# A change to a kernel

A Trainium2 kernel in raw Bass. Each change is traced through the code before it is run; then its result is given, and at the end why.

## The inputs

From the reference program:

~~~python
D_MODEL = 1024
BATCH = 1
SEQ = 512
DEPTH = 2
DEC_BATCH = 8
DEC_SEQ = 4
PAST_LEN = 2048
PAGE_SIZE = 128
HEAD_DIM = 64
NSA_W = D_MODEL // 2
GM_W = D_MODEL // 4
POOL_W = D_MODEL // 4
MIX_W = NSA_W + GM_W + POOL_W
N_HEADS = NSA_W // HEAD_DIM
N_KV_HEADS = 2
GROUP = N_HEADS // N_KV_HEADS
CMP_STRIDE = 16
CMP_LEN = 2 * CMP_STRIDE
CMP_HID = HEAD_DIM
SLC_BLOCK = 64
SLC_TOPK = 16
WINDOW = 512
WIN_QB = 128
SLC_QC = 32
FORCE_SCORE = 1.0e4
ROPE_THETA = 10000.0
SCALE = HEAD_DIM ** -0.5
GM_HEADS = GM_W // HEAD_DIM
GM_CHUNK = 128
POOL_GROUPS = 4
POOL_GW = POOL_W // POOL_GROUPS
POOL_WINDOWS = (2, 4, 8, 16)
POOL_HIST = max(POOL_WINDOWS) - 1
D_FF = 256 * ((8 * D_MODEL // 3 + 255) // 256)
ALPHA = (2 * DEPTH) ** 0.25
BETA = (8 * DEPTH) ** -0.25
LN_EPS = 1e-5
Q_W = N_HEADS * HEAD_DIM
KV_W = 2 * N_KV_HEADS * HEAD_DIM
GATE_W = 3 * N_HEADS
N_IN = SPLITS[-1] + POOL_W
kernel_name = 'nsa_gmlp_pool_hybrid_step'
~~~

The reference program's inputs, by name, type and shape:

~~~text
x_prompt: float32 [1, 512, 1024]
x_sample: float32 [8, 4, 1024]
cache_kv_cmp: float32 [2, 160, 128, 2, 2, 64]
cache_kv_slc: float32 [2, 160, 128, 2, 2, 64]
state_kv_win: float32 [2, 8, 512, 2, 2, 64]
state_pool: float32 [2, 8, 15, 256]
page_table: int32 [8, 16]
ln_g: float32 [2, 3, 1024]
ln_b: float32 [2, 3, 1024]
ffn_w_in: float32 [2, 2, 1024, 5632]
ffn_w_out: float32 [2, 2, 2816, 1024]
w_in: float32 [2, 1024, 2072]
w_o: float32 [2, 1024, 1024]
cmp_pe: float32 [2, 2, 32, 64]
cmp_w1: float32 [2, 2, 32, 64, 64]
cmp_w2: float32 [2, 2, 64, 64]
gm_ln_g: float32 [2, 256]
gm_ln_b: float32 [2, 256]
gm_ws: float32 [2, 4, 128, 128]
gm_b: float32 [2, 4, 128]
pool_w: float32 [2, 4, 64, 64]
pool_scale: float32 [2, 256]
~~~

## The kernel

This version passes the check below. Parts that the changes do not touch are left out, as marked.

~~~python
import numpy as np
import concourse.bass as bass
from concourse import mybir
from contextlib import ExitStack
F32 = mybir.dt.float32
FR = mybir.dt.float32r
BF16 = mybir.dt.bfloat16
I32 = mybir.dt.int32
ACT = mybir.ActivationFunctionType
ALU = mybir.AluOpType
X = mybir.AxisListType.X
ds = bass.ds
P = 128
DEPTH, D, DFF = 2, 1024, 2816
TP, B, TS = 512, 8, 4
NS = B * TS
T = TP + NS
TH = T // 2
KD, KF = D // P, DFF // P
# ... lines 20 to 23 left out
CW, NCH = 352, 6
PJW = CW * NCH
C_KV, C_GT, C_U, C_V, C_P = 512, 1280, 1304, 1560, 1816
NT = TP // P
ROWS = [P] * NT + [NS]
# ... lines 29 to 46 left out
NC_S, NC_P = PAST // 16 - 1, TP // 16 - 1
NTOP = 13
WINS = (2, 4, 8, 16)
NWI, NWO, NCR = 50, 22, 18
NW0 = NWI // 2 - 2
# ... lines 52 to 57 stand in the diff
_at = 0
for _n, _w in (("cos", 5 * 32), ("sin", 5 * 32), ("ident", P), ("ones", P), ("cadd", 4 * 31),
               ("wadd", TS), ("nadd", 2 * NS), ("headm", 24), ("selmap", 32), ("band", 4 * 143), ("band0", 4 * 16),
               ("bandh", 4 * 32), ("bandn", 4 * 32), ("tril", P), ("trils", 32), ("idx", 30), ("eps", 1)):
    CONST[_n] = (_at, _w)
# ... lines 63 to 66 left out
for _n, _w in (("ln", 48), ("gmgb", 512), ("ws", 512), ("gmb", 4), ("wss", 128), ("gmbs", 4), ("pw", 256),
# ... lines 68 to 71 left out
def at(l, per_layer, n):
    return l * per_layer + n
def loads_0(l, s):
    return at(l, NW0, s // 2 + 1 - (s > 2) - (s > KF + 8))
def tile_of(u):
    return NT - 1 - u // 16
def step(l, steps, name):
    return at(l, len(steps), steps.index(name) + 1)
def build(nc, x_in, wi, wo, cmp_t, slc_k, slc_v, win_k, win_v, win_rows, hist_rows, table, par, consts, tri,
# ... lines 81 to 83 left out
    sem = lambda n: ctx.enter_context(nc.semaphore(n))
    with ctx:
        x = sb("x", [P, KD, T])
        N_R, N_Q, N_K, N_C = KD * T, 4 * TP, 2 * TP, 2 * 4096
        at_m = -(-nc.sbuf_base // 32) * 32
        N_KC, N_VC = B * NC_S, B * P
        AT_KC = N_R + N_Q + N_K + N_C + P - NS
        M = sb("M", [P, AT_KC + max(N_KC + N_VC, 4 * T)])
# ... lines 92 to 97 left out
        H = sb("H", [P, KF * T])
# ... lines 99 to 101 left out
        XS = N_R + N_Q + N_K + N_C - 2 * KD * T
        kcT = M[:, AT_KC:AT_KC + N_KC].rearrange("p (b n) -> p b n", b=B)
        vc = M[:, AT_KC + N_KC:AT_KC + N_KC + N_VC].rearrange("p (b n) -> p b n", b=B)
        over = nc.alloc_sbuf_tensor_at
        wi_hi = over("wi_hi", [P, 2, 16, P], FR, offset=at_m)
        wo_hi = [over("wo_hi%d" % p, [P, KF * P], FR, offset=at_m + 4 * (XS - (p + 1) * KF * P)) for p in range(2)]
        KH = (4, 6, KF)
        h_hi = [over("h_hi%d" % n, [P, b - a, T], FR, offset=at_m + 4 * o)
                for n, (a, b, o) in enumerate(((0, KH[0], AT_KC), (KH[0], KH[1], 0), (KH[1], KH[2], XS)))]
        h_lo = over("h_lo", [P, KF, T], FR, offset=at_h)
        wi_lo = over("wi_lo", [P, 2, 16, P], FR, offset=at_wi)
        wm_hi = over("wm_hi", [P, 2, 16, P], FR, offset=at_wo)
        wi_first = over("wi_first", [P, 16, P], FR, offset=at_m + 4 * (XS - KF * P))
        third_raw = WO[:, 0, 0:2048].rearrange("p (k n) -> p k n", k=16)
        third_lo = over("third_lo", [P, 16, P], FR, offset=at_wo)
        wo_lo = over("wo_lo", [P, 2, KF * P], FR, offset=at_wo)
        xs_flat = over("xs", [P, 2 * KD * T + P - NS], FR, offset=at_m + 4 * XS)
        xs = xs_flat[:, 0:2 * KD * T].rearrange("p (a k t) -> p a k t", a=2, k=KD)
        Qblk = sb("Qblk", [P, B, 2, TS, 4])
        hidb = sb("hidb", [HD, 4, 2, P])
        Z = sb("Z", [P, 3264])
# ... lines 123 to 128 left out
        PS = ctx.enter_context(nc.psum_tensor("PS", [P, 8, 512], F32))
        cat = R[:, :].rearrange("p (k t) -> p k t", k=KD)
        h = H[:, :].rearrange("p (k t) -> p k t", k=KF)
        pj = H[:, 0:5 * PJW].rearrange("p (t c) -> p t c", t=5)
# ... lines 133 to 136 left out
        sil = Z[:, 0:2 * T].rearrange("p (a h t) -> p a h t", a=2, h=2)
        sq = Z[:, 0:T]
        mu, rs = Z[:, 2 * T:3 * T], Z[:, 3 * T:4 * T]
        ysum, qsum = Z[:, 4 * T:5 * T], Z[:, 5 * T:6 * T]
        WOF = WO[:, :, :].rearrange("p a n -> p (a n)")
        pbuf = WOF[:, 0:3 * TP].rearrange("p (a n) -> p a n", a=3)
# ... lines 143 to 146 left out
        ptbuf = WOF[:, 3 * TP:7 * TP].rearrange("p (a c n) -> p a c n", a=2, c=NT)
# ... lines 148 to 168 left out
        pooled = Z[:, 0:2 * T].rearrange("p (a t) -> p a t", a=2)
# ... lines 170 to 192 left out
        wi_done, wo_done, cr_freed = sem("wi_done"), sem("wo_done"), sem("cr_freed")
        sil_ready, gu_freed = sem("sil_ready"), sem("gu_freed")
        y_ready, y_added, sq_ready = sem("y_ready"), sem("y_added"), sem("sq_ready")
        sums_ready, stats_ready, var_ready, std_ready = (sem("sums_ready"), sem("stats_ready"), sem("var_ready"),
# ... lines 197 to 202 stand in the diff
        pe_ready, peb_ready = sem("pe_ready"), sem("peb_ready")
        cm_ready, cm_freed, hp_ready, hid_ready = sem("cm_ready"), sem("cm_freed"), sem("hp_ready"), sem("hid_ready")
        w2_ready, kc_ready = sem("w2_ready"), sem("kc_ready")
        sm_pe, sm_dve, sm_act, sm_toact = sem("sm_pe"), sem("sm_dve"), sem("sm_act"), sem("sm_toact")
# ... lines 207 to 223 left out
        x_split, first_split = sem("x_split"), sem("first_split")
        half_ready, hi_ready, wo_early = sem("half_ready"), sem("hi_ready"), sem("wo_early")
        waited = sem("waited")
        def own(eng):
            eng.sem_inc(waited, 1)
        block = ctx.enter_context(nc.Block())
        @block.sync
        def _(sp):
            def load_wi(l, s, p):
                sp.wait_ge(wi_done, at(l, NWI, s + 1))
                sp.dma_start(WI[:, p, :, :], wi[ds(l * NWI + s, 1), :, :].rearrange("o p (k n) -> p (o k) n", k=16)
                             ).then_inc(wi_full[p], 16)
            def load_third(l, s):
                sp.dma_start(third_raw, wi[ds(l * NWI + s, 1), :, :].rearrange("o p (k n) -> p (o k) n", k=16)
                             ).then_inc(third_full, 16)
            def load_wo(l, s, p):
                sp.wait_ge(wo_done, at(l, NWO, s + 1))
                sp.dma_start(WO[:, p, :], wo[ds(l * NWO + s, 1), :, :].rearrange("o p n -> p (o n)")
# ... lines 242 to 267 left out
            sp.dma_start(x[:, :, TH:T], x_in[:, :, TH:T]).then_inc(x_late, 16)
# ... lines 269 to 275 left out
            with sp.Fori(0, DEPTH) as l:
# ... lines 277 to 293 left out
                sp.wait_ge(wo_done, at(l, NWO, KD + NCH + 2))
# ... lines 295 to 328 left out
            for a in range(2):
                sp.wait_ge(x_ready, NX * DEPTH - 2 * KD + KD * (a + 1) + 1)
# ... lines 331 to 336 left out
        def _(pool):
# ... lines 338 to 340 left out
            pool.drain()
            nc.gpsimd.tensor_tensor(xs_flat[:, 2 * KD * T:2 * KD * T + P - NS], pad, pad, ALU.subtract)
            pool.drain().then_inc(set_up, 1)
            def low_wo(n, p):
                pool.wait_ge(wo_rounded, n)
                nc.gpsimd.tensor_tensor(wo_lo[:, p, :], WO[:, p, :], wo_hi[p][:, :].bitcast(F32),
                                        ALU.subtract).then_inc(wo_split, 1)
            def load_groups(l, first, src, a):
                for h in range(2):
                    pool.wait_ge(cr_freed, at(l, NCR, first + 1 + 2 * a + h))
                    own(pool)
                    with pool.Fori(2, 4) as j:
                        pages = nc.values_load_multi_w_load_instructions(
                            pt_sb[0:1, ds(4 * NPG * a + NPG * j + LOT * h, LOT)], engines=[mybir.EngineType.Pool],
                            min_val=0, max_val=NPHYS - 1)[1]
                        for n, page in enumerate(pages):
                            pool.dma_start(CR[:, h, ds((LOT * j + n) * P, P)],
                                           src[ds(l * NPHYS + page, 1), :, :].rearrange("o p n -> p (o n)")
                                           ).then_inc(cr_late[h], 16)
            pool.wait_ge(tab_loaded, 16)
            own(pool)
            with pool.Fori(0, DEPTH) as l:
                pool.wait_ge(x_ready, at(l, NX, 1))
                own(pool)
                pool.dma_start(PR[:, :], par[ds(l, 1), :, :].rearrange("o p n -> p (o n)")).then_inc(par_loaded, 16)
# ... lines 366 to 372 stand in the diff
                lw = lambda t, n: t[ds(l, 1)].rearrange(n)
                pool.dma_start(lw(o_pool_p, "o s n -> (o s) n"), pj[P - 15:P, NT - 1, C_P:C_P + 256]).then_inc(stored, 16)
                load_groups(l, B, slc_k, 0)
                ops = lw(o_pool_s, "o b s n -> (o b) s n")
                pool.dma_start(ops[:, 0:11, :], lw(hist_rows, "o b s n -> (o b) s n")[:, 4:15, :]).then_inc(stored, 16)
                pool.dma_start(lw(o_pool_s, "o b s n -> (o b) s n")[:, 11:15, :],
                               pj[0:NS, NT, C_P:C_P + 256]).then_inc(stored, 16)
# ... lines 380 to 383 left out
                for i, (op, os) in enumerate(((o_cmp_p, o_cmp_s), (o_slc_p, o_slc_s), (o_win_p, None))):
                    c0 = C_KV + 256 * i
                    pool.dma_start(op[ds(l, 1)].rearrange("o (t p) n -> p (o t) n", p=P),
                                   pj[:, 0:NT, c0:c0 + 256]).then_inc(stored, 16)
                    if os is not None:
                        pool.dma_start(lw(os, "o s n -> (o s) n"), pj[0:NS, NT, c0:c0 + 256]).then_inc(stored, 16)
                    else:
                        pool.dma_start(ows[:, 508:512, :], pj[0:NS, NT, c0:c0 + 256]).then_inc(stored, 16)
                pool.wait_ge(gv_ready, at(l, 1, 1))
                own(pool)
                pool.dma_start(lw(o_gv, "o s n -> (o s) n"), pj[0:NS, NT, C_V:C_V + 256]).then_inc(stored, 16)
# ... lines 395 to 401 left out
                low_wo(at(l, NWR, NCH + 1), 0)
                with pool.Fori(1, KD // 2 - 1) as i:
                    for p in range(2):
                        low_wo(at(l, NWR, NCH + p + 1) + 2 * i, p)
# ... lines 406 to 408 left out
        def _(pe):
            def mm(out, lhsT, rhs, start, stop):
                return nc.tensor.matmul(out, lhsT, rhs, start=start, stop=stop, skip_group_check=True)
# ... lines 412 to 415 left out
            def half(l, p, a, ws, x_at=None, between=None):
                for k in range(KD):
                    if x_at is not None:
                        pe.wait_ge(x_split, at(l, NX, x_at + KD * a + k + 1))
# ... lines 420 to 427 left out
            def first_half(l, f, x_at, between=None):
                pe.wait_ge(first_split, at(l, 2, f + 1))
                pe.wait_ge(gu_freed, at(l, 44, 22 * f + 1))
                own(pe)
                half(l, 0, 0, w_first, x_at, between)
            def ffn_in(l, f, x_at):
                def item(n, p, low=None):
                    ws = (wi_hi[:, p, :, :], wi_lo[:, p, :, :] if low is None else low)
                    pe.wait_ge(wi_split, at(l, 2 * (KF - 1), (KF - 1) * f) + n)
                    pe.wait_ge(gu_freed, at(l, 44, 22 * f + 1) + n)
# ... lines 438 to 448 left out
                pe.wait_ge(gu_freed, at(l, 44, 22 * f + 2))
# ... lines 450 to 459 left out
            def ffn_out_3(l, bo):
# ... lines 461 to 468 left out
                def begin(i, p, halves=False, first=False):
                    if first and p == 0:
                        pe.wait_ge(wo_split, at(l, NWR - 3, NCH - 2 + 1))
                    elif first:
                        pe.wait_ge(wo_early, at(l, 3, 3))
                    elif not halves:
                        pe.wait_ge(wo_split, at(l, NWR - 3, NCH - 2 + p) + 2 * i)
                    pe.wait_ge(y_added, at(l, NY, y0 + p + 1) + 2 * i)
# ... lines 477 to 485 left out
                def last_pair():
# ... lines 487 to 497 left out
                    pe.drain().then_inc(wo_done, 2)
# ... lines 499 to 504 left out
            def ffn_out(l, f, bo, beside):
                y0 = Y_AT[0]
                pe.wait_ge(gu_freed, at(l, 44, 22 * (f + 1) + 2))
                own(pe)
                def product(p, k, a):
                    return mm(PS[:, 2 * p + a, 0:TH], WO[:, p, k * P:(k + 1) * P],
                              h[:, k, a * TH:(a + 1) * TH], k == 0, k == KF - 1)
                def begin(i, p):
                    pe.wait_ge(wo_full[p], 16 * (at(l, NWO // 2 - p, bo // 2 + 1) + i))
                    pe.wait_ge(y_added, at(l, NY, y0 + p + 1) + 2 * i)
                    own(pe)
                def item(i, p, first=False):
# ... lines 517 to 519 left out
                    for k in range(KF):
                        for a in range(2):
                            last = product(p, k, a)
# ... lines 523 to 526 left out
                def last_item(i, p):
                    begin(i, p)
                    beside(i, p, 0)
                    for a in range(2):
                        for k in range(KF):
                            last = product(p, k, a)
# ... lines 533 to 537 left out
                    pe.drain().then_inc(wo_done, 1)
# ... lines 539 to 542 left out
                        item(i, p)
                item(KD // 2 - 1, 0)
                last_item(KD // 2 - 1, 1)
            def ln_stats(l, s, a):
                pe.wait_ge(sums_ready, at(l, 6, 2 * s + a + 1))
# ... lines 548 to 554 stand in the diff
                                 k == 0, k == KD - 1)
                def chunk(i, p, first=False):
                    if first:
                        pe.wait_ge(wo_early, at(l, 3, 2))
# ... lines 559 to 571 stand in the diff
                        pe.wait_ge(x_split, at(l, NX, 2 * KD + KD * a + k + 1))
# ... lines 573 to 579 stand in the diff
                chunk(0, 1, True)
                with pe.Fori(1, NCH // 2) as i:
# ... lines 582 to 588 stand in the diff
                    pe.wait_ge(tr_freed, at(l, 10, u + 1))
                    if u >= 8:
                        own(pe)
                    bank = PS[:, 5 + u % 2, :]
                    if u < 8:
                        for t in range(NT):
                            if u < 4:
                                src = pj[:, t, u * P:(u + 1) * P]
                            else:
                                c0 = (C_KV + 256, C_KV + 512, C_KV, C_KV + 128)[u - 4]
                                src = pj[:, t, c0:c0 + P]
                            last = nc.tensor.transpose(bank[:, t * P:(t + 1) * P], src, ident)
                    elif u == 8:
                        for g in range(4):
                            last = nc.tensor.transpose(bank[:, g * NS:(g + 1) * NS], pj[0:NS, NT, g * P:(g + 1) * P],
                                                       ident[0:NS, 0:NS])
                    else:
                        for i in range(2):
                            last = nc.tensor.transpose(bank[:, i * NS:(i + 1) * NS],
                                                       pj[0:NS, NT, C_KV + 256 * (i + 1):C_KV + 256 * (i + 1) + P],
                                                       ident[0:NS, 0:NS])
                    last.then_inc(tr_ready, 1)
            def hidden(v, prompt=False):
                for j in range(8):
                    for kv in range(2 if prompt else 1):
# ... lines 614 to 620 left out
                        last = mm(out, w1[:, 8 * (v % 2) + j, :], src, j == 0 and kv == 0, j == 7)
                last.then_inc(cm_ready, 1)
            def compressed(base, v, n):
                c, hb = v % 2, hidb[:, 2 + v % 2, :, :]
                pe.wait_ge(hid_ready, base + v + 2)
                pe.wait_ge(kc_ready, base + v + 1)
# ... lines 627 to 633 left out
            def compress_pe(l):
                pe.wait_ge(wi_full[0], 16 * loads_0(l, KF))
                pe.wait_ge(par_loaded, 16 * at(l, 1, 1))
                pe.wait_ge(gu_freed, at(l, 44, 22 + 2))
# ... lines 638 to 645 left out
            def compress_beside(l):
                def beside(i, p, after):
# ... lines 648 to 650 left out
                    for v in (2 * p, 2 * p + 1):
                        if after:
                            compressed(base, v, NC_S)
                        else:
                            pe.wait_ge(cm_freed, base + v + 1)
                            hidden(v)
                    if not after:
                        pe.drain().then_inc(cr_freed, 1)
                return beside
            def compress_prompt(l):
                base = at(l, 18, 16)
                pe.wait_ge(tr_freed, at(l, 10, 10 + 2))
                for v in range(2):
                    pe.wait_ge(cm_freed, base + v + 1)
# ... lines 665 to 702 left out
            def win_scores(l):
# ... lines 704 to 715 left out
                pe.drain().then_inc(cr_freed, 1)
# ... lines 717 to 726 left out
            def win_values(l):
# ... lines 728 to 739 left out
                pe.drain().then_inc(cr_freed, 1)
            def slc_scores(l, n):
# ... lines 742 to 754 left out
                pe.drain().then_inc(cr_freed, 1)
# ... lines 756 to 770 left out
            def slc_values(l, n):
# ... lines 772 to 785 left out
                pe.drain().then_inc(cr_freed, 1)
# ... lines 787 to 792 left out
            def give_back(l):
                pe.wait_ge(sm_dve, step(l, DVE_STEPS, "outputs_taken"))
                pe.wait_ge(o_freed, at(l, 16, 16))
                pe.drain().then_inc(wi_done, 2)
            def prompt_compressed(l):
                pe.wait_ge(kc_ready, at(l, 18, 18 + 2))
# ... lines 799 to 823 left out
            def prompt_attention(l, pieces):
                def unit(u):
                    return tile_of(u), u // 4 % 4, u // 2 % 2, u % 2
                def scores(u):
# ... lines 828 to 833 left out
                    mm(PS[:, u % 2, n - P:n], TRI[:, 1, :], TRI[:, 0, :], False, True).then_inc(sc_ready, 1)
# ... lines 835 to 916 left out
            def mixer_out(l):
# ... lines 918 to 920 left out
                def begin(n, q):
                    pe.wait_ge(y_added, at(l, NY, Y_AT[1] + 2 * n + q + 1))
                    own(pe)
                for n in range(KD // 2 - 1):
# ... lines 925 to 933 left out
                    pe.drain().then_inc(wi_done, 1)
# ... lines 935 to 945 left out
                pe.drain().then_inc(wi_done, 1)
# ... lines 947 to 988 left out
        def _(act):
            def af(out, in_, func, **kw):
                return nc.scalar.activation(out, in_, func, **kw)
            def round_wi(l, bi, p, i):
                act.wait_ge(wi_full[p], 16 * ((at(l, NWI // 2, bi // 2 + 1) if p else loads_0(l, bi + 4) - 2) + i))
                af(wi_hi[:, p, :, :], WI[:, p, :, :], ACT.Copy).then_inc(wi_rounded, 1)
            def round_wo(l, bo, p, i):
                act.wait_ge(wo_full[p], 16 * (at(l, NWO // 2 - p, bo // 2 + 1) + i))
                af(wo_hi[p][:, :], WO[:, p, :], ACT.Copy).then_inc(wo_rounded, 1)
            def round_first(l, bi):
                act.wait_ge(wi_full[0], 16 * loads_0(l, bi))
                af(wi_first[:, :, :], WI[:, 0, :, :], ACT.Copy).then_inc(wi_rounded, 1)
            def round_third(l, f):
                act.wait_ge(third_full, 16 * at(l, 2, f + 1))
                af(wi_hi[:, 0, :, :], third_raw, ACT.Copy).then_inc(wi_rounded, 1)
            def ffn_in(l, f, bi):
                def silu(i, p):
                    act.wait_ge(wi_done, at(l, NWI, (KF + 6) * f + p + 3) + 2 * i)
                    act.wait_ge(gu_freed, at(l, 44, 22 * f + p + 1) + 2 * i)
                    af(sil[:, p, :, :], PS[:, 4 * p:4 * p + 2, 0:TH], ACT.Silu).then_inc(sil_ready, 1)
# ... lines 1009 to 1021 left out
            def round_pair(l, k):
                n = (k >= KH[0]) + (k >= KH[1])
                o = k - (0, KH[0], KH[1])[n]
                act.wait_ge(gu_freed, at(l, 44, KF + k + 2 + 2))
                af(h_hi[n][:, o:o + 2, :], h[:, k:k + 2, :], ACT.Copy).then_inc(h_rounded, 1)
# ... lines 1027 to 1031 left out
            def round_wm(l, n):
                act.wait_ge(wi_full[n % 2], 16 * (at(l, NWI // 2, (KF + 2) // 2 + 1 + n // 2) if n % 2
                                                  else loads_0(l, KF + 2 + n)))
                af(wm_hi[:, n % 2, :, :], WI[:, n % 2, :, :], ACT.Copy).then_inc(wm_rounded, 1)
            def mixer_out(l):
                for k in range(KD):
                    act.wait_ge(ct_done, at(l, 3, min(max(k - 2, 1), 3)))
                    af(xs[:, 0, k, :], cat[:, k, :], ACT.Copy).then_inc(cat_rounded, 1)
                round_wm(l, 1)
                for k in range(KD - 2):
                    act.wait_ge(y_added, at(l, NY, Y_AT[1] + k + 3))
                    af(sq, x[:, k, :], ACT.Square).then_inc(sq_ready, 1)
                    if k in (1, 3):
                        round_wm(l, k // 2 + 2)
            def square_half(l, s, n, k, a):
                act.wait_ge(y_added, at(l, NY, Y_AT[s] + n + 3))
                af(sq[:, a * TH:(a + 1) * TH], x[:, k, a * TH:(a + 1) * TH], ACT.Square).then_inc(sq_ready, 1)
            def squares_3(l):
                def square(i, p):
                    act.wait_ge(y_added, at(l, NY, Y_AT[2] + p + 3) + 2 * i)
                    af(sq, x[:, ds(2 * i + p, 1), :].rearrange("p o t -> p (o t)"), ACT.Square).then_inc(sq_ready, 1)
# ... lines 1053 to 1059 left out
                for n in range(2):
                    act.wait_ge(end_full[n], 16 * at(l, 1, 1))
                    s = slice(n * HALF, (n + 1) * HALF)
                    af(wo_hi[1][:, s], WO[:, 1, s], ACT.Copy).then_inc(end_rounded, 1)
            def squares(l, beside):
                def square(i, p):
                    beside(i, p)
                    act.wait_ge(y_added, at(l, NY, Y_AT[0] + p + 3) + 2 * i)
                    af(sq, x[:, ds(2 * i + p, 1), :].rearrange("p o t -> p (o t)"), ACT.Square).then_inc(sq_ready, 1)
# ... lines 1069 to 1073 left out
            def deviation(l, s, a):
                act.wait_ge(var_ready, at(l, 6, 2 * s + a + 1))
                r = rs[:, a * TH:(a + 1) * TH]
                af(r, r, ACT.Sqrt, bias=cst("eps")).then_inc(std_ready, 1)
                act.wait_ge(par_loaded, 16 * at(l, 1, 1))
            def rounded(l, s, a, k):
                act.wait_ge(xn_ready, at(l, NX, 2 * KD * s + KD * a + k + 1))
                sl = slice(a * TH, (a + 1) * TH)
                af(xs[:, 0, k, sl], x[:, k, sl], ACT.Identity, bias=lnp[:, s, 1, k:k + 1]).then_inc(hi_ready, 1)
            def shifted(l, s, a, k):
                act.wait_ge(x_split, at(l, NX, 2 * KD * (s + 1) + KD * a + k + 1))
                xk = x[:, k, a * TH:(a + 1) * TH]
                af(xk, xk, ACT.Identity, bias=lnp[:, s, 1, k:k + 1]).then_inc(x_ready, 1)
            def ln(l, s):
# ... lines 1088 to 1123 left out
                if s == 1:
                    round_third(l, 1)
                for k in range(3, KD):
                    shifted(l, s, 1, k)
                if s == 2:
# ... lines 1129 to 1138 stand in the diff
                        take(i, p)
# ... lines 1140 to 1145 stand in the diff
                for r, ts in ((P, slice(0, NT)), (NS, slice(NT, 5))):
                    last = af(pj[0:r, ts, C_U:C_U + 512], pj[0:r, ts, C_U:C_U + 512], ACT.Gelu_apprx_tanh)
                last.then_inc(acts_done, 1)
            def gelu(base, v, n):
                act.wait_ge(hp_ready, base + v + 1)
                act.wait_ge(w2_ready, base + v + 1)
                af(hidb[:, 2 + v % 2, :, 0:n], hidb[:, 0, :, 0:n], ACT.Gelu_apprx_tanh,
                   bias=peb[:, v % 2:v % 2 + 1]).then_inc(hid_ready, 1)
            def compress_pe(l):
                act.wait_ge(pe_ready, at(l, 1, 1))
                af(peb[:, :], PS[0:HD, 7, 0:2], ACT.Copy)
                act.drain().then_inc(peb_ready, 1)
# ... lines 1158 to 1162 left out
            def cmp_exp(l):
                act.wait_ge(sm_toact, step(l, TO_ACT_STEPS, "cmp_maxima"))
                for a in range(2):
                    last = af(cmp_p[:, a, 0:NC_S], PS[:, 5, a * P:a * P + NC_S], ACT.Exp, bias=neg_max[:, 0, a:a + 1],
                              accum_out=row_sum[:, 0, a:a + 1])
                last.then_inc(sm_act, 1)
            def win_exp(l):
                act.wait_ge(sm_toact, step(l, TO_ACT_STEPS, "win_maxima"))
                for a in range(2):
                    last = af(win_p[:, a, :], win_p[:, a, :], ACT.Exp, bias=neg_max[:, 1, a:a + 1],
                              accum_out=row_sum[:, 1, a:a + 1])
                last.then_inc(sm_act, 1)
            def slc_exp(l, a):
                act.wait_ge(sm_toact, step(l, TO_ACT_STEPS, "slc_maxima_%d" % a))
                af(slc_p[:, a, :], slc_p[:, a, :], ACT.Exp, bias=neg_max[:, 2, a:a + 1],
                   accum_out=row_sum[:, 2, a:a + 1]).then_inc(sm_act, 1)
            def win_columns(l):
                act.wait_ge(sm_pe, step(l, PE_STEPS, "win_turned"))
                for a in range(2):
                    af(win_pT[:, a, :, :], PS[:, 6 + a, :].rearrange("p (c n) -> p c n", c=NW), ACT.Copy)
                af(new_pT[:, 0, :, :], PS[0:NS, 5, 0:256].rearrange("p (a n) -> p a n", a=2), ACT.Copy).then_inc(sm_act, 1)
            def new_columns(l):
                act.wait_ge(sm_pe, step(l, PE_STEPS, "new_turned"))
                af(new_pT[:, 1, :, :], PS[0:NS, 5, 0:256].rearrange("p (a n) -> p a n", a=2), ACT.Copy).then_inc(sm_act, 1)
            def slc_columns(l, n):
                act.wait_ge(sm_pe, step(l, PE_STEPS, "slc_turned_%d" % n))
                af(WI[:, n // 4, n % 4 * 4:n % 4 * 4 + 4, :], PS[:, 6 + n % 2, :].rearrange("p (c n) -> p c n", c=4),
                   ACT.Copy).then_inc(sm_act, 1)
            def key_scores(l, n):
                a, h = n // 2, n % 2
                for q in range(2):
                    act.wait_ge(sk_ready, at(l, 8, 2 * n + q + 1))
                    k0 = (LOT * h + 4 * q) * P
                    af(slc_p[:, a, k0:k0 + 512], PS[:, 6 + q, :], ACT.Copy).then_inc(sk_freed, 1)
            def prompt_compressed(l):
                act.wait_ge(sm_toact, step(l, TO_ACT_STEPS, "cp_scores"))
                af(cp_rows, cp_rows, ACT.Exp).then_inc(sm_act, 1)
                key_scores(l, 0)
            def prompt_attention(l, pieces):
                def turned(u):
# ... lines 1203 to 1207 left out
                    af(ptbuf[:, w % 2, 0:t + 1, u % 2 * P:(u % 2 + 1) * P],
                       PS[:, 2 + u % 2, 0:n].rearrange("p (c n) -> p c n", n=P), ACT.Copy).then_inc(ptc_ready, 1)
# ... lines 1210 to 1221 left out
            def pooling(l):
# ... lines 1223 to 1230 left out
                act.drain()
# ... lines 1232 to 1234 left out
            for a in range(2):
                act.wait_ge((x_loaded, x_late)[a], 16)
                for k in range(KD):
                    sl = slice(a * TH, (a + 1) * TH)
                    af(xs[:, 0, k, sl], x[:, k, sl], ACT.Copy).then_inc(hi_ready, 1)
# ... lines 1240 to 1243 left out
            with act.Fori(0, DEPTH) as l:
# ... lines 1245 to 1251 left out
                af(grs, gmv[:, :, 1], ACT.Sqrt, bias=cst("eps")).then_inc(gstd_ready, 1)
# ... lines 1253 to 1274 left out
        def _(dve):
            V = nc.vector
            def settle():
                dve.drain()
            def tt(out, a, b, op):
                return V.tensor_tensor(out, a, b, op)
# ... lines 1281 to 1291 left out
            def ffn_in(l, f):
                def product(i, p):
                    dve.wait_ge(sil_ready, at(l, 44, 22 * f + p + 1) + 2 * i)
                    V.scalar_tensor_tensor(h[:, ds(2 * i + p, 1), :].rearrange("p o (a t) -> p (o a) t", a=2),
                                           sil[:, p, :, :], 0.5, PS[:, 4 * p + 2:4 * p + 4, 0:TH],
                                           ALU.mult, ALU.mult).then_inc(gu_freed, 1)
# ... lines 1298 to 1315 left out
            def low_h(l):
                for k in range(KH[1], KF, 2):
                    low_pair(l, k)
                dve.wait_ge(wo_rounded, at(l, NWR, NCH + 2))
                tt(wo_lo[:, 1, :], WO[:, 1, :], wo_hi[1][:, :].bitcast(F32), ALU.subtract).then_inc(wo_early, 1)
            def add_y(l, s, beside=None):
# ... lines 1322 to 1324 left out
                dve.wait_ge(x_ready, at(l, NX, 2 * KD * s + 1))
                own(dve)
                def whole(i, p):
# ... lines 1328 to 1331 left out
                    else:
                        dve.wait_ge(wo_done, at(l, NWO, (KD + NCH) * (s // 2) + p + 3) + 2 * i)
# ... lines 1334 to 1337 left out
                    dve.drain().then_inc(y_added, 1)
# ... lines 1339 to 1350 left out
            def add_half(l, s, a, n, after=None):
# ... lines 1352 to 1356 left out
                dve.drain().then_inc(y_added, 1)
# ... lines 1358 to 1362 left out
                if n == len(chunks) - 1:
                    dve.drain().then_inc(sums_ready, 1)
# ... lines 1365 to 1376 left out
            def normalise(l, s, a, beside):
# ... lines 1378 to 1381 left out
                def low(k):
                    dve.wait_ge(hi_ready, at(l, NX, 2 * KD * (s + 1) + KD * a + k + 1))
                    V.scalar_tensor_tensor(xs[:, 1, k, sl], x[:, k, sl], lnp[:, s, 1, k:k + 1],
                                           xs[:, 0, k, sl].bitcast(F32), ALU.add, ALU.subtract).then_inc(x_split, 1)
# ... lines 1386 to 1390 left out
                for k in range(KD + 2):
# ... lines 1392 to 1398 left out
                    if 3 <= k < KD - 1:
                        settle()
                    if k in beside:
                        beside[k]()
            def ln(l, s, after=None):
                dve.wait_ge(par_loaded, 16 * at(l, 1, 1))
                if s == 0:
                    dve.wait_ge(wo_rounded, at(l, NWR, 1))
                    tt(wo_lo[:, 0, :], WO[:, 0, :], wo_hi[0][:, :].bitcast(F32), ALU.subtract).then_inc(wo_early, 1)
# ... lines 1408 to 1413 left out
                    tt(wo_lo[:, 1, :], WO[:, 1, :], wo_hi[1][:, :].bitcast(F32), ALU.subtract).then_inc(wo_early, 1)
# ... lines 1415 to 1424 left out
                if s == 2:
                    for n in range(2):
                        dve.wait_ge(end_rounded, at(l, 2, n + 1))
                        c = slice(n * HALF, (n + 1) * HALF)
                        tt(wo_lo[:, 1, c], WO[:, 1, c], wo_hi[1][:, c].bitcast(F32), ALU.subtract).then_inc(end_split, 1)
# ... lines 1430 to 1432 left out
                    normalise(l, 2, 0, {5: lambda: add_half(l, 2, 1, 0)})
                    low_first(at(l, 2 * KF, 2 * KF + 1))
                    add_half(l, 2, 1, 1)
                    variance(l, 2, 1)
# ... lines 1437 to 1446 stand in the diff
                          for i in range(3)]
                    parts = [(q, 0, 8)] + [(ks[i], 512 + P * i, 2) for i in range(3)]
                    if t:
                        settle()
# ... lines 1451 to 1455 left out
                    settle()
                    for src, o, n in parts:
                        a = ta[:, o:o + n * HD].rearrange("p (n a d) -> p n a d", n=n, a=2)
                        b = tb[:, o:o + n * HD].rearrange("p (n a d) -> p n a d", n=n, a=2)
# ... lines 1460 to 1465 stand in the diff
                wss = prm("wss", NS).rearrange("p (h t) -> p h t", h=4)
                for hh in range(4):
                    tt(ws[:, hh, :], ws[:, hh, :], cst("tril"), ALU.mult)
                    tt(wss[:, hh, :], wss[:, hh, :], cst("trils", NS), ALU.mult)
                dve.wait_ge(acts_done, at(l, 1, 1))
                for t in range(5):
                    V.bn_stats(gst[0:ROWS[t], t, :], pj[0:ROWS[t], t, C_V:C_V + 256])
                settle()
                for t in range(5):
                    V.bn_aggr(gmv[0:ROWS[t], t, :], gst[0:ROWS[t], t, :])
                settle()
# ... lines 1477 to 1479 left out
                settle()
                for t in range(5):
                    r = ROWS[t]
                    v = pj[0:r, t, C_V:C_V + 256]
                    V.tensor_scalar(v, v, gmv[0:r, t, 0:1], grs[0:r, t:t + 1], ALU.subtract, ALU.mult)
                settle()
                for op, o in ((ALU.mult, 0), (ALU.add, 256)):
                    for t in range(5):
                        r = ROWS[t]
                        v = pj[0:r, t, C_V:C_V + 256]
                        tt(v, v, prm("gmgb", r)[:, o:o + 256], op)
                    settle()
                dve.sem_inc(gv_ready, 1)
            def rows_to_cols(l):
                for u in range(10):
# ... lines 1495 to 1514 left out
                    last.then_inc(tr_freed, 1)
            def hidden_sum(base, v, n, pages):
# ... lines 1517 to 1526 left out
                dve.drain().then_inc(cm_freed, 1)
                tt(hidb[:, 0, :, 0:n - 1], hidb[:, 0, :, 0:n - 1], hidb[:, 1, :, 1:n], ALU.add)\
                    .then_inc(hp_ready, 1)
            def compressed(base, v, n, b):
# ... lines 1531 to 1539 left out
                last.then_inc(kc_ready, 1)
# ... lines 1541 to 1561 left out
            def add_rows(br):
# ... lines 1563 to 1565 left out
                dve.drain().then_inc(sm_dve, 1)
            def cmp_maxima(l):
# ... lines 1568 to 1570 left out
                dve.drain().then_inc(sm_toact, 1)
# ... lines 1572 to 1580 left out
            def cmp_take(l):
# ... lines 1582 to 1590 left out
                dve.drain().then_inc(sm_dve, 1)
# ... lines 1592 to 1612 left out
            def mask(l):
# ... lines 1614 to 1616 left out
                dve.drain().then_inc(sm_dve, 1)
            def win_rows(l):
# ... lines 1619 to 1625 left out
                dve.drain().then_inc(sm_dve, 1)
                for a in range(2):
                    maxima_of(l, win_p[:, a, :], 1, a)
                dve.drain().then_inc(sm_toact, 1)
# ... lines 1630 to 1634 left out
            def slc_rows(l, a):
# ... lines 1636 to 1641 left out
                dve.drain().then_inc(sm_toact, 1)
# ... lines 1643 to 1647 left out
            def take_outputs(l):
# ... lines 1649 to 1654 left out
                dve.drain().then_inc(sm_dve, 1)
# ... lines 1656 to 1698 left out
            def prompt_attention(l, pieces):
# ... lines 1700 to 1703 left out
                def weights(u):
# ... lines 1705 to 1710 left out
                    V.tensor_scalar(pbuf[:, u % 3, 0:n], pbuf[:, u % 3, 0:n], w8[:, u % 2:u % 2 + 1],
                                    pj[:, t, gt:gt + 1], ALU.mult, ALU.mult).then_inc(weighted, 1)
                def take(i):
# ... lines 1714 to 1717 left out
                    dve.drain().then_inc(o_freed, 1)
# ... lines 1719 to 1727 left out
            def gather_outputs(l):
                for g in range(4):
                    V.tensor_copy(cat[:, g, 0:TP].rearrange("p (t n) -> p t n", t=NT), pj[:, 0:NT, g * P:(g + 1) * P])
            def gating(l):
                for t in range(5):
                    r = ROWS[t]
                    dve.wait_ge(gm_ready, at(l, 5, t + 1))
                    b = (prm("gmb") if t < NT else prm("gmbs", NS)).rearrange("p (h o) -> p h o", o=1)\
                        .to_broadcast([r, 4, HD])
                    tmp = Z[0:r, 1088:1344].rearrange("p (h d) -> p h d", h=4)
                    tt(tmp, PS[0:r, t, 0:256].rearrange("p (h d) -> p h d", h=4), b, ALU.add)
                    settle()
                    u = pj[0:r, t, C_U:C_U + 256]
                    tt(u, u, Z[0:r, 1088:1344], ALU.mult).then_inc(gm_done, 1)
                    settle()
            def pooling(l):
                for g in range(4):
# ... lines 1745 to 1748 left out
                    V.tensor_copy(pooled[0:HD, g % 2, 0:TP], PS[0:HD, bank, :])
                    V.tensor_copy(pooled[0:HD, g % 2, TP:T], PS[0:HD, bank + 1, 0:NS])
                    dve.drain().then_inc(pd_done, 1)
            def turn_rows(l):
                dve.drain().then_inc(ct_done, 1)
                for k in range(2):
                    dve.wait_ge(ct_ready, at(l, 2, k + 1))
# ... lines 1756 to 1762 stand in the diff
            for a in range(2):
                for k in range(KD):
                    sl = slice(a * TH, (a + 1) * TH)
                    dve.wait_ge(hi_ready, 1 + KD * a + k)
                    tt(xs[:, 1, k, sl], x[:, k, sl], xs[:, 0, k, sl].bitcast(F32), ALU.subtract).then_inc(x_split, 1)
# ... lines 1768 to 1771 left out
            with dve.Fori(0, DEPTH) as l:
# ... lines 1773 to 1794 left out
                for k in range(KD):
                    dve.wait_ge(cat_rounded, at(l, KD, k + 1))
                    tt(xs[:, 1, k, :], cat[:, k, :], xs[:, 0, k, :].bitcast(F32), ALU.subtract).then_inc(cat_split, 1)
# ... lines 1798 to 1938 left out
~~~

## The check

Each version is built for the chip and then run in the instruction-level simulator with its race detector on. The run must end, and the outputs must be finite and agree with the reference within bounds. A version can fail by a data race, a semaphore race, a deadlock, NaN or inf, wrong values, a read of memory that it has not written, or a refusal by the build. The simulator fills memory that was never written with NaN and refuses most reads of bytes that still belong to an earlier tile.

## Change 1, to the kernel above

~~~diff
--- before.py
+++ after.py
@@ -52,6 +52,7 @@
 NWR, HALF = NCH + KD - 1, KF // 2 * P
 NY, Y_AT = 29, (0, 9, 19)
 NHF, HF_AT = 10, (0, 2, 6)
+NPJ = NCH * NT
 NX = 3 * 2 * KD
 CR_DMAS = 4 * NPG + 1 + 2 * NPG + 2 * NPG
 CONST = {}
@@ -197,6 +198,7 @@
                                                          sem("std_ready"))
         xn_ready, x_ready = sem("xn_ready"), sem("x_ready")
         pj_ready, pj_freed, acts_done = sem("pj_ready"), sem("pj_freed"), sem("acts_done")
+        sp_ready, sp_freed = sem("sp_ready"), sem("sp_freed")
         rope_ready, gvar_ready, gstd_ready, gv_ready = (sem("rope_ready"), sem("gvar_ready"), sem("gstd_ready"),
                                                         sem("gv_ready"))
         tr_ready, tr_freed = sem("tr_ready"), sem("tr_freed")
@@ -366,7 +368,9 @@
                 with pool.Fori(0, NCH // 2 - 1) as i:
                     for p in range(2):
                         low_wo(at(l, NWR, p + 3) + 2 * i, p)
-                pool.wait_ge(pj_freed, at(l, 30, 30 + 5))
+                pool.wait_ge(pj_freed, at(l, NPJ, NPJ + NT))
+                own(pool)
+                pool.wait_ge(sp_freed, at(l, NCH, NCH + 1))
                 own(pool)
                 pool.wait_ge(wo_done, at(l, NWO, KD + NCH + 2))
                 own(pool)
@@ -548,7 +552,16 @@
                 for i, src in enumerate((ysum, qsum)):
                     mm(PS[:, 4 + 2 * i + a, 0:TH], ones, src[:, a * TH:(a + 1) * TH], True, True).then_inc(stats_ready, 1)
             def project(l):
+                def sample(p, k):
+                    w = xs[:, :, k, TP:T]
+                    w = xs_flat[:, k * T + TP:k * T + TP + KD * T + 64]
+                    ws = bass.AP(w.tensor, w.offset, [w.ap[0], [KD * T, 2], [1, 64]])
+                    for n, part in enumerate((wo_hi[p], wo_lo[:, p, :])):
+                        r = mm(PS[:, NT, 0:CW], ws, part[:, k * CW:(k + 1) * CW], k == 0 and n == 0, k == KD - 1 and n == 1)
+                    return r
                 def product(p, t, k):
+                    if t == NT:
+                        return sample(p, k)
                     return three(PS[:, t, 0:CW],
                                  [xs_flat[:, o:o + P] for o in (k * T + t * P, (KD + k) * T + t * P)],
                                  [w[:, k * CW:(k + 1) * CW] for w in (wo_hi[p], wo_lo[:, p, :])],
@@ -559,13 +572,17 @@
                     else:
                         pe.wait_ge(wo_split, at(l, NWR - 3, p + 1) + 2 * (i - 1))
                     for t in range(5):
-                        pe.wait_ge(pj_freed, at(l, 30, 5 * p + t + 1) + 10 * i)
+                        if t < NT:
+                            pe.wait_ge(pj_freed, at(l, NPJ, NT * p + t + 1) + 2 * NT * i)
+                        else:
+                            pe.wait_ge(sp_freed, at(l, NCH, p + 1) + 2 * i)
                         for k in range(KD):
                             last = product(p, t, k)
-                        last.then_inc(pj_ready, 1)
+                        last.then_inc(pj_ready if t < NT else sp_ready, 1)
                     pe.drain().then_inc(wo_done, 1)
                 pe.wait_ge(wo_early, at(l, 3, 1))
-                pe.wait_ge(pj_freed, at(l, 30, 5))
+                pe.wait_ge(pj_freed, at(l, NPJ, NT))
+                pe.wait_ge(sp_freed, at(l, NCH, 1))
                 own(pe)
                 for a, tiles in ((0, (0, 1)), (1, (2, 3, 4))):
                     for k in range(KD):
@@ -573,7 +590,7 @@
                         for t in tiles:
                             last = product(0, t, k)
                             if k == KD - 1:
-                                last.then_inc(pj_ready, 1)
+                                last.then_inc(pj_ready if t < NT else sp_ready, 1)
                         if a == 0 and k == 1:
                             ln_stats(l, 0, 1)
                 pe.drain().then_inc(wo_done, 1)
@@ -582,7 +599,8 @@
                     for p in range(2):
                         chunk(i, p)
             def rows_to_cols(l):
-                pe.wait_ge(pj_freed, at(l, 30, 30 + 5))
+                pe.wait_ge(pj_freed, at(l, NPJ, NPJ + NT))
+                pe.wait_ge(sp_freed, at(l, NCH, NCH + 1))
                 pe.wait_ge(rope_ready, at(l, 5, 5))
                 own(pe)
                 for u in range(10):
@@ -1129,10 +1147,9 @@
                     round_third(l, 2)
             def project(l):
                 def take(i, p):
-                    for t in range(5):
-                        r = ROWS[t]
-                        act.wait_ge(pj_ready, at(l, 30, 5 * p + t + 1) + 10 * i)
-                        af(pj[0:r, t, ds(2 * CW * i + CW * p, CW)], PS[0:r, t, 0:CW], ACT.Copy)\
+                    for t in range(NT):
+                        act.wait_ge(pj_ready, at(l, NPJ, NT * p + t + 1) + 2 * NT * i)
+                        af(pj[:, t, ds(2 * CW * i + CW * p, CW)], PS[:, t, 0:CW], ACT.Copy)\
                             .then_inc(pj_freed, 1)
                 with act.Fori(0, NCH // 2 - 1) as i:
                     for p in range(2):
@@ -1140,6 +1157,8 @@
                         round_wo(l, KD, p, i + 1)
                 for p in range(2):
                     take(NCH // 2 - 1, p)
+                act.wait_ge(sp_freed, at(l, NCH, NCH + 1))
+                own(act)
                 act.drain()
                 for r, ts in ((P, slice(0, NT)), (NS, slice(NT, 5))):
                     af(pj[0:r, ts, C_GT:C_GT + 24], pj[0:r, ts, C_GT:C_GT + 24], ACT.Sigmoid)
@@ -1437,10 +1456,22 @@
                     low_wi(l, 2, 1, 1)
                     normalise(l, 2, 1, {})
                     low_third(l, 2)
+            def sample_take(l, c):
+                dve.wait_ge(sp_ready, at(l, NCH, c + 1))
+                o = pj[0:NS, NT, c * CW:(c + 1) * CW]
+                V.tensor_copy(o, PS[64:64 + NS, NT, 0:CW])
+                settle()
+                tt(o, o, PS[0:NS, NT, 0:CW], ALU.add)
+                dve.drain().then_inc(sp_freed, 1)
             def rope(l):
-                dve.wait_ge(pj_freed, at(l, 30, 5 * -(-C_GT // CW) + 5))
+                nq = -(-C_GT // CW)
+                for c in range(nq):
+                    sample_take(l, c)
+                dve.wait_ge(pj_freed, at(l, NPJ, NT * nq + NT))
                 for t in range(5):
                     r = ROWS[t]
+                    if t == NT:
+                        sample_take(l, nq)
                     ta, tb = Z[0:r, 0:896], Z[0:r, 896:1792]
                     q = pj[0:r, t, 0:512].rearrange("p (n a d) -> p n a d", n=8, a=2)
                     ks = [pj[0:r, t, C_KV + 256 * i:C_KV + 256 * i + P].rearrange("p (n a d) -> p n a d", n=2, a=2)
@@ -1460,6 +1491,8 @@
                         tt(src[:, :, 0, :], a[:, :, 0, :], b[:, :, 1, :], ALU.subtract)
                         last = tt(src[:, :, 1, :], a[:, :, 1, :], b[:, :, 0, :], ALU.add)
                     last.then_inc(rope_ready, 1)
+                for c in range(nq + 1, NCH):
+                    sample_take(l, c)
             def gv_norm(l):
                 dve.wait_ge(par_loaded, 16 * at(l, 1, 1))
                 ws = prm("ws").rearrange("p (h t) -> p h t", h=4)
@@ -1756,7 +1789,7 @@
                     V.tensor_copy(cat[:, 4 + k, 0:TP], PS[:, 2 - 2 * k, :])
                     V.tensor_copy(cat[:, 4 + k, TP:T], PS[:, 3 - 2 * k, 0:NS])
                     dve.drain().then_inc(ct_done, 1)
-            for s, n in ((gu_freed, 2), (y_added, 2), (pj_freed, 5), (tr_freed, 2), (cm_freed, 2), (kc_ready, 2)):
+            for s, n in ((gu_freed, 2), (y_added, 2), (pj_freed, NT), (sp_freed, 1), (tr_freed, 2), (cm_freed, 2), (kc_ready, 2)):
                 dve.sem_inc(s, n)
             dve.wait_ge(set_up, 1)
             own(dve)
~~~

### Trace

**Step 1. The hunks in order.**
1. Adds `NPJ = NCH * NT` = 6·4 = 24.
2. New semaphores `sp_ready`, `sp_freed`.
3. Pool: the wait before its stores from `pj` becomes `pj_freed` at 24l+28 and `sp_freed` at 6l+7.
4. PE: `sample`, a matmul with a hand-built stationary pattern over `xs_flat`, output in PSUM bank 4; `product` routes t = 4 there.
5. PE `chunk` and chunk 0: waits and increments split between `pj_*` (tiles 0..3) and `sp_*` (tile 4).
6. PE `rows_to_cols`: waits on both counters.
7. ACT `take`: only tiles 0..3, with counts of 24 per layer.
8. ACT: waits `sp_freed` before Sigmoid and Gelu.
9. DVE: `sample_take` copies and adds from bank 4 into `pj[0:32, 4, ...]`; `rope` calls it.
10. DVE seeds: `pj_freed` 4, `sp_freed` 1.

**Step 2. Bounds of the stationary pattern.** T = 544, TP = 512, KD·T = 4352. For k = 0 the hi run is columns 512..575 and the lo run 4864..4927. For k = 3: 2144..2207 and 6496..6559. For k = 7: 4320..4383 and 8672..8735. `xs_flat` is 2·8·544+96 = 8800 wide, and the intermediate slice for k = 7 ends at 4320+4352+64 = 8736. All is inside. The partition step is `w.ap[0]`, the later dims step along the row, so the SBUF rule on dim 0 in the Trainium skill holds. Step 4352 fits 16 bits. The free size is 2·64 = 128 stationary columns, and the moving part is 352 wide, under one bank. The preceding `w = xs[:, :, k, TP:T]` is dead.

**Step 3. Are all those bytes written?** Only 32 of each 64 columns are sample tokens; the other 32 spill. For k < 7 they are tokens 0..31 of k+1, in half a = 0. Chunk 0 goes through all of a = 0, with `x_split` at `at(l, NX, 2 * KD + KD * a + k + 1)`, before tile 4 starts in a = 1, so these are written, hi and lo. For k = 7 hi spills into lo k = 0 tokens 0..31, also half 0; lo spills into 8704..8735, the pad that Pool writes with `ALU.subtract` before `set_up`. The sample tokens (half 1) are covered by the a = 1 wait for the same k. The spill yields output rows 32..63 and 96..127, which nobody reads.

**Step 4. Is the product the same sum?** Rows 0..31 collect x_hi·w_hi + x_hi·w_lo; rows 64..95 collect x_lo·w_hi + x_lo·w_lo. Start is set at k = 0, n = 0 only and stop at k = 7, n = 1, so sixteen matmuls make one group in bank 4. `sample_take` adds rows 64..95 to rows 0..31. The name `three` suggests that the old form lacked lo·lo, which is tiny; its body is left out. In chunk 0 the groups in banks 2, 3 and 4 interleave by k, yet each owns a bank, so one group's start does not clear another's bits.

**Step 5. Legality of `sample_take`.** `V.tensor_copy(o, PS[64:96, 4, 0:352])` has one PSUM input, and SBUF output at partition 0, fp32; both starts are quadrant starts. Then `tt(o, o, PS[0:32, ...])` takes one input from SBUF and one from PSUM, within the limit of one PSUM tensor input. The copy's result is read by the add on the same engine: `settle()` stands between. The add's result is followed by `dve.drain().then_inc(sp_freed, 1)`.

**Step 6. Counts of `pj_*`.** The seed is 4. Layer 0: chunk 0 waits 4; chunk 1, t = 0 waits 5, t = 3 waits 8; chunk 5 (i = 2, p = 1), t = 3 waits 4+3+1+16 = 24, met by chunk 4's fourth take, 4+20. The end is 28 = `at(0, 24, 28)`. Layer 1 chunk 0 waits 24+4 = 28, the same end. ACT's `pj_ready` waits are 1..4, then 5..8, up to 24. PE raises tiles 0, 1, 2, 3 in that order in chunk 0 also. Exact.

**Step 7. Counts of `sp_*`.** The seed is 1. Chunk c waits `sp_freed` ≥ 6l+c+1: chunk 0 at 1, chunk 1 at 2 after `sample_take(0)`, chunk 5 at 6. `sp_ready` reaches c+1 after chunk c. nq = ceil(1280/352) = 4: calls are 0..3, then 4 at t = 4, then 5 from `range(5, 6)`. Six per layer, ending at 7 = `at(0, 6, 7)`; layer 1 begins at 7. Only DVE increments `sp_freed`, and only PE `sp_ready`.

**Step 8. Can the new coupling lock?** PE chunk 1 stops at t = 4 until DVE is in `rope`. DVE there waits on chunk 0, already done. After takes 0..3 DVE waits `pj_freed` ≥ 4·4+4 = 20, given by ACT's takes through chunk 3, needing PE only through chunk 3. PE chunk 5's tile 4 needs take 4, which follows the prompt tiles' rope; those need nothing of chunk 5. ACT waits for 6l+7 after its last take, and DVE reaches `gv_norm`'s `acts_done` wait only after `rope`. `wo_early` for chunk 1 is signalled in `ln`. The DVE loop body between `ln` and `rope` is left out; no printed wait there depends on chunk 1.

**Step 9. What did the removed tile-4 take protect?** ACT's old `take` waited for tile 4 before `round_wo(l, KD, p, i + 1)` overwrote `wo_hi[p]`. Now ACT can leave after tile 3 while PE still reads `wo_hi[p]` for `sample`. Is the overwrite free to run? `round_wo` waits `wo_full[p]`, whose threshold at i+1 = 1, p = 0 is the sixth load of the slot, item 10. `load_wo` for item 10 waits `wo_done` ≥ 11; with the two seeds that `s + 1` implies, this means items 0..8 are finished, item 8 being chunk 0. PE raises `wo_done` on `pe.drain()` after tile 4. So the load, and the rounding after it, come behind the last sample read. `wo_lo` follows `wo_rounded`, so it is behind too.

**Step 10. Other readers and writers.** Bank 4 is reused by `rows_to_cols` and later only after `sp_freed` 6l+7. ACT reads banks 0..3 while DVE reads bank 4, so no collision. `ln_stats(l, 0, 1)` uses banks 5 and 7. The `pj` sample rows alias `h`; PE's reads of `h` come before `sp_ready` in its queue, and matmuls complete in order. ACT's Sigmoid over `slice(NT, 5)` stands behind `sp_freed`; Pool's stores and PE's transposes wait on both counters.

**Step 11. Rope's columns.** K columns end below 1280; chunks 0..3 cover 0..1407. `sample_take(4)` writes 1408..1759, `sample_take(5)` 1760..2111, both outside what `rope` works on. At t = 4, chunks 0..3 have been drained into place.

**Step 12. Forecast.** No fault is found. The riskiest new access is PE's late read of `wo_hi[p]` for tile 4 against ACT's rounding, closed by `sp.wait_ge(wo_done, at(l, NWO, s + 1))` in `load_wo`. What remains open is builder acceptance of the 3-D stationary pattern, on which the Trainium skill does not say anything against, and unseen waits on the old count of 30. A pass is expected.

Verdict before the run: it passes the check (chance of passing: 84 in 100).

### Result

The version was refused by the build.

~~~text
AssertionError: matmul: the stationary operand (lhsT) lowers to [[8800, 128], [4352, 2], [1, 64]], which must be a [K, M] pattern with exactly one free dimension (got 3 dims including the partition dim); slice or rearrange lhsT so its free dims merge (the compiler back end: "RHS AP can only have one free dimension")
  line 591, in project: last = product(0, t, k)
  line 564, in product: return sample(p, k)
  line 560, in sample: r = mm(PS[:, NT, 0:CW], ws, part[:, k * CW:(k + 1) * CW], k == 0 and n == 0, k == KD - 1 and n == 1)
  line 415, in mm: return nc.tensor.matmul(out, lhsT, rhs, start=start, stop=stop, skip_group_check=True)
~~~

## Trying a fix

The build rejects the stationary operand of `sample`: beside the partition dim, [4352, 2] and [1, 64] are two free dims, and lhsT may have one. `bass.AP(w.tensor, w.offset, [w.ap[0], [KD * T, 2], [1, 64]])` sets this off. KD·T = 8·544 = 4352 is the distance from hi to lo, while one dim of step 1 would need the lo run 64 columns after the hi run, so they cannot merge. The repair here is to supply hi and lo of the 32 sample tokens side by side for every k. Packing them in `low`, before its `x_split` increment, keeps two matmuls per k. The first 8·64 = 512 columns of M end below `wo_hi`, which starts at 6912 - 2·2816 = 1280; no printed line uses them then, so they are likely free.

~~~diff
--- before.py
+++ after.py
@@ -119,4 +119,5 @@
         xs_flat = over("xs", [P, 2 * KD * T + P - NS], FR, offset=at_m + 4 * XS)
         xs = xs_flat[:, 0:2 * KD * T].rearrange("p (a k t) -> p a k t", a=2, k=KD)
+        xs_pair = over("xs_pair", [P, KD, 2 * NS], FR, offset=at_m)
         Qblk = sb("Qblk", [P, B, 2, TS, 4])
         hidb = sb("hidb", [HD, 4, 2, P])
@@ -554,9 +555,8 @@
             def project(l):
                 def sample(p, k):
-                    w = xs[:, :, k, TP:T]
-                    w = xs_flat[:, k * T + TP:k * T + TP + KD * T + 64]
-                    ws = bass.AP(w.tensor, w.offset, [w.ap[0], [KD * T, 2], [1, 64]])
+                    ws = xs_pair[:, k, :]
                     for n, part in enumerate((wo_hi[p], wo_lo[:, p, :])):
-                        r = mm(PS[:, NT, 0:CW], ws, part[:, k * CW:(k + 1) * CW], k == 0 and n == 0, k == KD - 1 and n == 1)
+                        r = mm(PS[0:2 * NS, NT, 0:CW], ws, part[:, k * CW:(k + 1) * CW],
+                               k == 0 and n == 0, k == KD - 1 and n == 1)
                     return r
                 def product(p, t, k):
@@ -1401,4 +1401,8 @@
                 def low(k):
                     dve.wait_ge(hi_ready, at(l, NX, 2 * KD * (s + 1) + KD * a + k + 1))
+                    if s == 0 and a == 1:
+                        V.tensor_copy(xs_pair[:, k, 0:NS], xs[:, 0, k, TP:T].bitcast(F32))
+                        V.scalar_tensor_tensor(xs_pair[:, k, NS:2 * NS], x[:, k, TP:T], lnp[:, s, 1, k:k + 1],
+                                               xs[:, 0, k, TP:T].bitcast(F32), ALU.add, ALU.subtract)
                     V.scalar_tensor_tensor(xs[:, 1, k, sl], x[:, k, sl], lnp[:, s, 1, k:k + 1],
                                            xs[:, 0, k, sl].bitcast(F32), ALU.add, ALU.subtract).then_inc(x_split, 1)
@@ -1460,5 +1464,5 @@
                 dve.wait_ge(sp_ready, at(l, NCH, c + 1))
                 o = pj[0:NS, NT, c * CW:(c + 1) * CW]
-                V.tensor_copy(o, PS[64:64 + NS, NT, 0:CW])
+                V.tensor_copy(o, PS[NS:2 * NS, NT, 0:CW])
                 settle()
                 tt(o, o, PS[0:NS, NT, 0:CW], ALU.add)
~~~

`xs_pair[:, k, :]` has one free dim of 64 columns, so the builder should accept it. Its two halves fill PSUM rows 0..31 and 32..63, which `sample_take` adds. Both packing instructions stand after the `hi_ready` wait and before the DVE increment of `x_split` that PE awaits, and no count changes. The main risk is an unseen user of M's first 512 columns during the projection; a count or bank race that the refusal hid is the other. Chance of passing: 73 in 100.

The patched version passed the check.

The pass confirms that one run of 64 columns is accepted and that two matmuls per k over hi and lo give right values; the patched version was not run on a chip. The patch cures the fault for the check and keeps the change. It gives up reading `xs` in place: DVE makes two small packing writes per k. That the first 512 columns were free rested on left-out lines; this run showed no conflict there.

## Why change 1 failed

The rule that decides the case comes from the build: outside DoubleRow, a stationary operand as lowered has the partition dim and one free dim. Two free dims of count above 1 then pass for one only where the outer step equals the inner count times the inner step. Before the change, `three` took its stationary operands for tile 4 as plain runs, `xs_flat[:, o:o + P]`, high and low apart, so each had one free dim.

On a chip. The build refuses this version, so no program exists and nothing reaches a chip.

The trace in hindsight. Step 2 went wrong. It noted "The free size is 2·64 = 128 stationary columns" and checked bounds, the partition step and the 16-bit step field, and then treated the pattern as legal. The rule on dim 0 that it cited settles where an operand's partitions come from; the number of free dims of a stationary operand is a separate question. Step 12 named builder acceptance as open, but still expected a pass because it knew of no rule against the pattern.

The printed code pointed at the place. For tile 4 the change replaces the plain runs of `three` with the one hand-built access pattern in the diff. That does not prove the rule, but the form needed its own legality check. Step 12's choice of `wo_hi[p]` as the riskiest new access was therefore wrong too.

The counts in steps 6 and 7 hold, and the patched version passed with them unchanged. Step 10 slipped on one point without effect on the verdict: `rows_to_cols` writes `bank = PS[:, 5 + u % 2, :]`, which is banks 5 and 6, so it does not reuse bank 4.

To carry over. When a change gives a matmul a new stationary pattern, hand-built or sliced, check that its free dimensions merge into one run (outer step equal to inner count times inner step), not only its bounds and column count.
